# A change to a kernel

A Trainium2 kernel in raw Bass. Each change is traced through the code before it is run; then its result is given, and at the end why.

## The inputs

From the reference program:

~~~python
D_MODEL = 1024
BATCH = 1
SEQ = 128
DEPTH = 1
DEC_BATCH = 1
DEC_SEQ = 512
PAST_LEN = 128
GRID_W = 64
HEAD_DIM = 64
A_HEADS = 8
A_KV_HEADS = 2
A_WINDOW = 128
A_BLOCK = 128
B_HEADS = 8
NA_ROWS = 8
NA_COLS = 16
D_FF = -(-8 * D_MODEL // (3 * 256)) * 256
ROPE_BASE = 10000.0
RMS_EPS = 1e-6
NEG = -1e30
A_Q = A_HEADS * HEAD_DIM
A_KV = A_KV_HEADS * HEAD_DIM
B_W = B_HEADS * HEAD_DIM
D_IN = A_Q + 2 * A_KV + 3 * B_W + 2 * D_MODEL
SPLITS = [A_Q, A_Q + A_KV, A_Q + 2 * A_KV, A_Q + 2 * A_KV + B_W,
          A_Q + 2 * A_KV + 2 * B_W, A_Q + 2 * A_KV + 3 * B_W,
          A_Q + 2 * A_KV + 3 * B_W + D_MODEL]
kernel_name = "hybrid_dit_window_natten_prefix_step"
_drawn_inputs = setup_inputs
def setup_inputs(seed: int = 0) -> dict:
    key = jax.random.key(seed)
    ks = jax.random.split(key, 26)
    f32 = jnp.float32
    nrm = lambda k, s: jax.random.normal(k, s, dtype=f32)
    return {
        "x_prompt": nrm(ks[0], (BATCH, SEQ, D_MODEL)),
        "x_sample": nrm(ks[1], (DEC_BATCH, DEC_SEQ, D_MODEL)),
        "cache_a_k": nrm(ks[2], (DEC_BATCH, DEPTH, PAST_LEN, A_KV_HEADS, HEAD_DIM)),
        "cache_a_v": nrm(ks[3], (DEC_BATCH, DEPTH, PAST_LEN, A_KV_HEADS, HEAD_DIM)),
        "cache_b_k": nrm(ks[4], (DEC_BATCH, DEPTH, PAST_LEN, B_HEADS, HEAD_DIM)),
        "cache_b_v": nrm(ks[5], (DEC_BATCH, DEPTH, PAST_LEN, B_HEADS, HEAD_DIM)),
        "c": nrm(ks[6], (DEC_BATCH, D_MODEL)),
        "c_ctx": nrm(ks[7], (D_MODEL,)),
        "w_ada": nrm(ks[8], (DEPTH, D_MODEL, 6 * D_MODEL)) * (0.5 * D_MODEL ** -0.5),
        "b_ada": nrm(ks[9], (DEPTH, 6 * D_MODEL)) * 0.02,
        "g_attn": 1.0 + 0.05 * nrm(ks[10], (DEPTH, D_MODEL)),
        "w_in": nrm(ks[11], (DEPTH, D_MODEL, D_IN)) * D_MODEL ** -0.5,
        "q_norm_a": 1.0 + 0.05 * nrm(ks[12], (DEPTH, HEAD_DIM)),
        "k_norm_a": 1.0 + 0.05 * nrm(ks[13], (DEPTH, HEAD_DIM)),
        "q_norm_b": 1.0 + 0.05 * nrm(ks[14], (DEPTH, HEAD_DIM)),
        "k_norm_b": 1.0 + 0.05 * nrm(ks[15], (DEPTH, HEAD_DIM)),
        "sink_a": nrm(ks[16], (DEPTH, A_HEADS)),
        "rpb_b": 0.1 * nrm(ks[17], (DEPTH, B_HEADS, 2 * NA_ROWS - 1, 2 * NA_COLS - 1)),
        "w_out_a": nrm(ks[18], (DEPTH, A_Q, D_MODEL)) * A_Q ** -0.5,
        "w_out_b": nrm(ks[19], (DEPTH, B_W, D_MODEL)) * B_W ** -0.5,
        "w_o": nrm(ks[20], (DEPTH, D_MODEL, D_MODEL)) * D_MODEL ** -0.5,
        "g_ffn": 1.0 + 0.05 * nrm(ks[21], (DEPTH, D_MODEL)),
        "w_gate": nrm(ks[22], (DEPTH, D_MODEL, D_FF)) * D_MODEL ** -0.5,
        "w_up": nrm(ks[23], (DEPTH, D_MODEL, D_FF)) * D_MODEL ** -0.5,
        "w_down": nrm(ks[24], (DEPTH, D_FF, D_MODEL)) * D_FF ** -0.5,
    }
def setup_inputs(seed=0):
    import zlib
    import numpy as np
    out = dict(_drawn_inputs(seed))
    spreads = {}
    factors = {'cache_a_k': 7.559,
     'cache_a_v': 6.153,
     'cache_b_k': 5.789,
     'cache_b_v': 4.335,
     'q_norm_a': 8.0,
     'q_norm_b': 8.0,
     'sink_a': 64.0,
     'rpb_b': 8.0,
     'g_ffn': 3.932}
    for name, (base, spread) in spreads.items():
        noise = np.random.default_rng([zlib.crc32(name.encode()), seed]).standard_normal(out[name].shape)
        drawn = base * np.exp(spread * noise) if base else spread * noise
        out[name] = __import__('jax').numpy.asarray(drawn.astype(out[name].dtype))
    for name, factor in factors.items():
        out[name] = (out[name] * factor).astype(out[name].dtype)
    return out
~~~

## The kernel

This version passes the check below. Parts that the changes do not touch are left out, as marked.

~~~python
import numpy as np
import concourse.bass as bass
from concourse import mybir
from contextlib import ExitStack, contextmanager
P = 128
D_MODEL, D_FF = 1024, 2816
CTX, LAT = 128, 512
T = CTX + LAT
TH = T // 2
KT = D_MODEL // P
GRID_W, HD = 64, 64
ROWS = LAT // GRID_W
# ... lines 13 to 20 left out
RING = 4
N_QKV = 18
U_GATE = N_QKV
N_GATE = 8
N_GATE_ATT = 7
U_OUT = U_GATE + N_GATE
U_MERGE = U_OUT + 4
U_WO = U_MERGE + 12
# ... lines 29 to 33 left out
N_SEVEN = KT - SEVEN_N
def split_count(u):
    return u + 1 if u < U_SEVEN else u + 1 - 3 * N_SEVEN
def pe_count(u):
    if u < U_SEVEN:
        return u + 1
    if u < U_WO:
        return U_SEVEN + (u - U_SEVEN) // 3 + 1
    return u + 1 - 2 * N_SEVEN
SHIFT1, SCALE1, GATE1, SHIFT2, SCALE2, GATE2 = range(6)
# ... lines 44 to 51 left out
JOBS = []
# ... lines 53 to 62 left out
    i, half = tile_of(f)
# ... lines 64 to 68 left out
    return sum(f is None for _, f, _ in JOBS[:j])
# ... lines 70 to 82 left out
N_ADA2, ADA2_SLOTS = 4 * KT, 5
ADA2_OF = [0, 0, 0, 1, 2, 1, 1, 1, 1, 0, 0, 2, 2, 0, 1, 2, 2, 0]
ADA2_QKV = sum(ADA2_OF)
ADA2_A = 7
V_BADA, V_GATTN, V_GFFN, V_GAIN, V_SINK, N_VEC = 0, 48, 56, 64, 68, 76
C_IDENT, C_HEADS, C_ONE, C_SEL, C_COS, C_SIN, C_MASK, N_CONST = 0, 128, 130, 131, 133, 645, 1157, 1669
ADA_GRP, ADA_N = 4, 2 * P
QA, KA, QB, KB = 0, 4, 5, 9
N_QK = 13
# ... lines 92 to 97 stand in the diff
TR_QA, TR_KA, TR_QB, TR_KB, N_TR = 0, 5, 7, 12, 17
TURN_QA, TURN_QB, TURN_KB = [1, 2, 7, 3, 0], [5, 4, 6, 5, 4], [0, 1, 2, 0, 1]
ST_QA, ST_KA, ST_QB, ST_KB, N_STAT = 0, 40, 50, 90, 130
class Chain:
    def __init__(self, eng, sem):
        self.eng, self.sem, self.n, self.loop = eng, sem, 0, 0
    def mark(self, ins):
        ins.then_inc(self.sem, 1)
        self.n += 1
# ... lines 107 to 117 left out
def hybrid_dit_program(nc, x_t, c_t, w_ada1, w_ada, w_main, vecs, consts, cache_ka,
# ... lines 119 to 123 left out
    with ctx:
        def sb(name, shape, dt=F32, scope=ctx):
            return scope.enter_context(nc.sbuf_tensor(name, shape, dt))
        def sem(name):
            return ctx.enter_context(nc.semaphore(name))
        vec = sb("vec", [P, N_VEC])
        cst = sb("cst", [P, C_COS])
        mod = sb("mod", [P, 48 * 2])
        gain = sb("gain", [P, 2 * KT * 2])
        small = sb("small", [P, 64])
# ... lines 134 to 140 stand in the diff
        stat_sd = sb("stat_sd", [P, N_STAT])
        stat_r = sb("stat_r", [P, N_STAT])
        stage = sb("stage", [P, RING, 1024])
        w_hi = sb("w_hi", [P, RING, 1024], F32R)
        w_lo = sb("w_lo", [P, RING, 1024], F32R)
        h_hi = sb("h_hi", [P, KT, T], F32R)
        h_lo = sb("h_lo", [P, KT, T], F32R)
        s0 = ExitStack()
        scr = sb("scr", [P, 10 * T], scope=s0)
        def scr_tile(i):
            return scr[:, i * T:(i + 1) * T]
        sq = [scr_tile(i) for i in range(KT)]
        acc = scr_tile(2)
        rbc = scr_tile(3)
# ... lines 155 to 164 stand in the diff
        rope_s, rope_m = scr[:, 0:512], scr[:, 512:1024]
        ada_sb = [scr[:, 5760 + i * ADA_N:5760 + (i + 1) * ADA_N] for i in (0, 1)]
        ta, tb = scr_tile(0), scr_tile(1)
        ft_sb, ft_second = scr_tile(3), scr_tile(4)
        late, kept = scr_tile(4), [scr_tile(6 + i) for i in range(4)]
# ... lines 170 to 183 left out
        with ExitStack() as s1:
            x = sb("x", [P, KT * T], scope=s1)
            qk = sb("qk", [P, N_QK, T], scope=s1)
            va = sb("va", [P, 5, P], scope=s1)
            vb = sb("vb", [P, 4, 512], scope=s1)
            vbz = sb("vbz", [P, 2, 512], scope=s1)
# ... lines 190 to 192 left out
            cvb = sb("cvb", [P, 512], scope=s1)
            cossin = sb("cossin", [P, 2 * LAT], scope=s1)
            cos, sin = cossin[:, 0:LAT], cossin[:, LAT:2 * LAT]
# ... lines 196 to 207 stand in the diff
            junk_late = qk_flat[:, 2048:3072]
            ada1_st = ([qk[:, :, :].rearrange("p a t -> p (a t)")[:, i * 2048:(i + 1) * 2048] for i in range(4)]
                       + [vf[:, :, :].rearrange("p a t -> p (a t)")[:, 0:2048]])
# ... lines 211 to 238 left out
        ps = ctx.enter_context(nc.psum_tensor("ps", [P, 8, 512], F32))
        ident, heads1, one1 = cst[:, C_IDENT:C_IDENT + P], cst[:, C_HEADS:C_HEADS + 2], cst[:, C_ONE:C_ONE + 1]
        sel = cst[:, C_SEL:C_SEL + 2]
        def slot_ps(s):
            return ps[:, 2 * s:2 * s + 2, 0:TH]
        def halves(tile):
            return tile.rearrange("p (a b) -> p a b", a=2)
# ... lines 246 to 256 left out
        pool_set = sem("pool_set")
# ... lines 258 to 261 left out
        ada_dve = sem("ada_dve")
        mod1 = sem("mod1")
# ... lines 264 to 270 stand in the diff
        hi_done, lo_done, pe_unit = sem("hi_done"), sem("lo_done"), sem("pe_unit")
        act_read = sem("act_read")
# ... lines 273 to 275 left out
        cbc_moved = sem("cbc_moved")
# ... lines 277 to 279 left out
        bb_zero = sem("bb_zero")
        score_done, ttr_done, exp_done, norm_done, t_done, pt_done, pv_done, o_done = (
            sem(n) for n in ("score_done", "ttr_done", "exp_done", "norm_done", "t_done", "pt_done", "pv_done", "o_done"))
# ... lines 283 to 290 left out
        left_hi, left_lo, left_used = ({op: sem(f"{kind}_{op}") for op in LEFT} for kind in ("hi", "lo", "used"))
# ... lines 292 to 294 left out
        t_sum, t_hi_done, t_ready = sem("t_sum"), sem("t_hi_done"), sem("t_ready")
        p1_copied, c11_done, v_done, c22_done, c12_done, c21_done = (
# ... lines 297 to 304 stand in the diff
            if mixer == "A":
                k = qk[r, KA, :]
                if blk == 0:
                    return [(384, k[:, 0:CTX])]
                n = blk - 1
                keys = [k[:, CTX + 128 * (n - 1):CTX + 128 * n]] if n else []
# ... lines 311 to 324 left out
        def value_parts(mixer, t, blk, hh):
            lo = columns(mixer, t, blk)[0]
            if mixer == "A":
                c = slice(hh * HD, (hh + 1) * HD)
                if blk == 0:
                    return [(lo, P, va[:, 0, c])]
                n = blk - 1
                tiles = ([va[:, n, c]] if n else []) + [cva[:, c], va[:, n + 1, c]]
                tiles += [va[:, n + 2, c]] if n < 3 else []
                return [(lo + P * i, P, v) for i, v in enumerate(tiles)]
            c = slice(t * P + hh * HD, t * P + (hh + 1) * HD)
            if blk == 0:
                return [(0, P, vb[:, 0, c])]
            ctxp = [(0, P, cvb[:, c])]
            if blk == 1:
                return ctxp + [(192, P, vb[:, 1, c]), (64, P, vbz[:, 0, c])]
# ... lines 341 to 363 stand in the diff
        def ada2_slot(a):
            return a % ADA2_SLOTS if a < ADA2_QKV else 3 + a % 2 if a < ADA2_LATE else ADA2_SLOTS + (a - ADA2_LATE) % 2
        def ada2_unit(a):
            if a >= ADA2_LATE:
                return late_unit[(a - ADA2_LATE) % 2]
# ... lines 369 to 376 stand in the diff
            return 2 + k if k <= 2 else 6 + k % 2
        X_BY_SP, X_BY_ACT = (0, 2, 4, 5, 6, 7), (1, 3)
# ... lines 379 to 434 left out
        def _(sp):
# ... lines 436 to 493 left out
            def load_bias(t, j):
                sp.dma_start(bb[:, j, :, 128:384], rpb[t, j, :, :, :]).then_inc(bias_in[j], 16)
            for p in range(N_PAIRS):
                if p == 2 * ADA2_A:
                    sp.wait_ge(bb_zero, 1)
                    for j in range(4):
                        load_bias(0, j)
                mixer, t, blk = PAIRS[p]
                if mixer == "B" and blk and t < 3:
                    sp.wait_ge(ttr_done, 2 * p + 2)
                    load_bias(t + 1, blk - 1)
                if p == FIRST_B - 2:
                    load_ada2(ADA2_LATE)
# ... lines 507 to 516 stand in the diff
                if u == U_WO + RING:
# ... lines 518 to 539 left out
        @block.gpsimd
# ... lines 541 to 552 stand in the diff
                u, n = JOB_UNIT + 2 * j, job_half(j) * P
                pool.wait_ge(*unit_arrived(u + 1))
                pool.dma_start(left_stage("S1", j), w_main[u + 1, :, n:2 * n], accum_op=ALU.add).then_inc(s1_sum, 16)
# ... lines 556 to 563 left out
            def s2(j):
                pool.wait_ge(*sum_made("S1", j))
# ... lines 566 to 605 left out
        def _(act):
# ... lines 607 to 610 left out
            def h_tile(n, k, norm, cols):
# ... lines 612 to 615 left out
                for kind, part in ((0, slice(0, CTX)), (1, slice(max(cols.start, CTX), cols.stop))):
# ... lines 617 to 620 left out
                    ins = act.activation(h32[:, part], xn[k % 2][:, part], ACT.Identity,
                                         bias=mod[:, s:s + 1], scale=gain[:, g:g + 1])
# ... lines 623 to 748 left out
            for i in (3, 4):
# ... lines 750 to 787 stand in the diff
                    w = P // ROWS
# ... lines 789 to 818 stand in the diff
                act.activation(m_hi[:, n, :], gates[2 * n] if n < 4 else ta, ACT.Copy, scale=0.5).then_inc(mhi_done, 1)
            def gate_t_high(t):
                act.wait_ge(t_sum, t + 1)
                act.activation(gt_high[t], gt_full[t], ACT.Copy).then_inc(t_hi_done, 1)
            def gate_high(op, i):
# ... lines 824 to 826 left out
                act.activation(w_hi[:, slot, w], gate_stage(op, i), ACT.Copy).then_inc(left_hi[op], 1)
# ... lines 828 to 1050 left out
        def _(dve):
# ... lines 1052 to 1097 left out
            def ada2_part(a, v):
                if not v:
                    dve.wait_ge(ada2_in[ada2_slot(a)], ada2_arrived(a))
                ada_sum(a, 2 * KT + a, ada2_unit(a), v)
# ... lines 1102 to 1162 left out
            for u in range(3, N_QKV):
# ... lines 1164 to 1194 left out
                    rope_when(KA, TR_KA + 1)
                for _ in range(ADA2_OF[u]):
# ... lines 1197 to 1263 stand in the diff
                dve.wait_ge(yhi_done, k + 1)
                dve.tensor_tensor(y_lo[:, k, :], x[:, k * T:(k + 1) * T], y_hi[:, k, :].bitcast(F32),
                                  ALU.subtract).then_inc(y_ready, 1)
            split_lo(U_GATE + N_GATE_ATT + RING, (U_GATE + N_GATE_ATT) % RING)
# ... lines 1268 to 1277 stand in the diff
                    ins = dve.scalar_tensor_tensor(out=halves(dst), in0=halves(dst), scalar=1.0, in1=slot_ps(slot),
                                                   op0=ALU.add, op1=ALU.mult)
# ... lines 1280 to 1282 left out
            def merged_low(n):
                ga = gates[2 * n] if n < 4 else ta
                dve.wait_ge(mhi_done, n + 1)
                dve.scalar_tensor_tensor(out=m_lo[:, n, :], in0=ga, scalar=0.5, in1=m_hi[:, n, :].bitcast(F32),
                                         op0=ALU.mult, op1=ALU.subtract).then_inc(m_ready, 1)
# ... lines 1288 to 1337 left out
                dve.tensor_tensor(gate_stage("S1", i), gate_stage("A21", i), gate_stage("A22", i), ALU.add).then_inc(s1_own, 1)
# ... lines 1339 to 1341 left out
                dve.tensor_tensor(gate_stage("S2", i), gate_stage("S3", i), gate_stage("A22", i), ALU.add).then_inc(s2_own, 1)
# ... lines 1343 to 1352 left out
                dve.tensor_tensor(g_c11, gate_product("A12", i), g_p1, ALU.add).then_inc(c11_done, 1)
            def gate_u2_v(i):
                dve.wait_ge(left_used["S2"], i + 1)
                own.mark(dve.tensor_tensor(g_c21, gate_product("S2", i), g_p1, ALU.subtract))
                own.wait()
                dve.tensor_tensor(g_v, gate_product("S1", i), g_c21, ALU.add).then_inc(v_done, 1)
# ... lines 1359 to 1389 left out
            for i in range(N_SEVEN):
                more = i + 1 < N_SEVEN
# ... lines 1392 to 1431 left out
            for j in range(4):
                split_lo(U_WO + j + RING, (U_WO + j) % RING)
                dve.wait_ge(pe_unit, pe_count(U_WO + j))
                add_gated(j, j, GATE1).then_inc(dve_read, 1)
                dve.wait_ge(sq_done, KT + j + 1)
                if j == 1:
                    dve.tensor_tensor(acc, scr_tile(0), scr_tile(1), ALU.add).then_inc(sum2_done, 2)
                elif j > 1:
                    dve.wait_ge(sum2_done, j)
# ... lines 1441 to 1447 stand in the diff
                    dst = x[:, at + t0:at + t1]
                    ins = dve.scalar_tensor_tensor(out=dst, in0=ps[:, 2 * slot + half, t0:t1], scalar=mod[:, g:g + 1],
                                                   in1=dst, op0=ALU.mult, op1=ALU.add)
                ins.then_inc(x1_done, 1)
            def sum_half(half, n):
                i = 4 * half + n - 4
                dve.wait_ge(sq_done, KT + 4 + i + 1)
                dve.wait_ge(sum2_done, 4 + i)
                a = acc[:, half * TH:(half + 1) * TH]
                dve.tensor_tensor(a, a, sq2[i % 4], ALU.add).then_inc(sum2_done, 1)
# ... lines 1458 to 1505 left out
            def y_low(f):
                i, half = tile_of(f)
                end = TH if i < half else T
# ... lines 1509 to 1560 left out
                dve.tensor_tensor(left_stage("S1", j), left_stage("S1", j), left_stage("A22", j), ALU.add).then_inc(s1_own, 1)
# ... lines 1562 to 1564 left out
                dve.tensor_tensor(left_stage("S2", j), left_stage("A11", j), left_stage("S1", j), ALU.add).then_inc(s2_own, 1)
# ... lines 1566 to 1574 left out
                dve.tensor_tensor(by_half[:, H_C11, :], of_product("A12"), by_half[:, H_P1, :], ALU.add).then_inc(c11_done, 1)
            def u2_v_c12(j):
                dve.wait_ge(left_used["S2"], nth(j))
                own.mark(dve.tensor_tensor(by_half[:, H_U, :], of_product("S2"), by_half[:, H_P1, :], ALU.subtract))
                own.wait()
                dve.tensor_tensor(by_half[:, H_V, :], of_product("S1"), by_half[:, H_U, :], ALU.add).then_inc(v_done, 1)
# ... lines 1581 to 1682 left out
        def _(pe):
            def k_products(out, w_slot, wk, r_hi, r_lo, rk, start, stop):
                w = slice(wk * P, (wk + 1) * P)
                for n, (wt, rt) in enumerate(((w_hi, r_hi), (w_hi, r_lo), (w_lo, r_hi))):
                    for half in range(2):
                        ins = pe.matmul(out[:, half, :], wt[:, w_slot, w], rt[:, rk, half * TH:(half + 1) * TH],
                                        start=start and n == 0, stop=stop and n == 2)
                return ins
            def unit(slot, w_slot, r_hi, r_lo, nk=KT, before=None):
                for k in range(nk):
                    if before:
                        before(k)
                    ins = k_products(slot_ps(slot), w_slot, k, r_hi, r_lo, k, k == 0, k == nk - 1)
                return ins
# ... lines 1697 to 1851 left out
                turn_b(B_KB, i)
# ... lines 1853 to 1882 stand in the diff
                for c in range(len(parts[0])):
                    for hh in range(2):
# ... lines 1885 to 1922 stand in the diff
                    t = slice(TH, T) if op == "S4" else slice(0, TH)
                    return (h_hi, h_lo)[part][:, k + (0 if op == "A11" else 4), t]
                return (gt_high, gt_low)[part][("S1", "S2", "S3", "A22").index(op)][:, k, :]
# ... lines 1926 to 1932 stand in the diff
                for op in GATE_ORDER:
                    pe.wait_ge(*free[op])
                    pe.wait_ge(left_lo[op], i + 1)
                    if i == 0 and op not in ("A11", "A12", "S4"):
                        pe.wait_ge(t_ready, ("S1", "S2", "S3", "A22").index(op) + 1)
# ... lines 1938 to 1944 left out
            for n in range(KT):
# ... lines 1946 to 1951 stand in the diff
                    u = U_MERGE + 3 * (n - 4)
                    for m in range(2):
                        pe.wait_ge(lo_done, u + 1)
                        pe.wait_ge(dve_read, 3)
                        unit(2 + m, u % RING, h_hi, h_lo).then_inc(pe_unit, 1)
# ... lines 1957 to 1961 left out
                for k in range(KT):
                    if n < SEVEN_N:
                        if k == 0:
                            pe.wait_ge(lo_done, u + 1)
# ... lines 1966 to 1972 stand in the diff
                            pe.wait_ge(out_lo, 2 * (n - SEVEN_N) + k // 4 + 1)
                        slot, wk = 0, (k + 4) % 8
# ... lines 1975 to 1981 stand in the diff
            for j in (2, 3):
                pe.wait_ge(lo_done, split_count(U_WO + j))
                unit(j, (U_WO + j) % RING, m_hi, m_lo).then_inc(pe_unit, 1)
# ... lines 1985 to 1996 left out
            for half in range(2):
                for j in range(4):
                    if not half:
                        pe.wait_ge(lo_done, split_count(U_WO + 4 + j))
# ... lines 2001 to 2007 stand in the diff
            for half in range(2):
                for j in range(4):
                    if not half:
                        pe.wait_ge(lo_done, split_count(U_FFN + j))
# ... lines 2012 to 2014 left out
                    if half:
                        ins.then_inc(pe_unit, 1)
                    elif j == 1:
                        rms2_stats(1)
            for m in range(2):
                pe.wait_ge(lo_done, split_count(U_FFN + 4 + m))
# ... lines 2021 to 2057 left out
            for j in range(len(JOBS)):
                if j == 0:
                    free = dict(A11=(a32_done, 2), S1=(a32_done, 2), A12=(a32_done, 2), S4=(a32_done, 2),
                                S2=(silu_done, 3), S3=(silu_done, 3), A22=(a32_done, 3))
                else:
                    free = dict(A11=(p1_copied, nth(j - 1)), S1=(v_done, nth(j - 1)), A12=(c11_done, nth(j - 1)), S4=(c12_done, nth(j - 1)),
# ... lines 2064 to 2074 left out
def _main_units(w_in, w_out_a, w_out_b, w_o, w_gate, w_up, w_down):
    head_cols = np.arange(A_HEADS * HD).reshape(2, 4, HD).transpose(1, 0, 2).reshape(-1)
    win = _tiles(w_in)
    def rows(w, per):
# ... lines 2079 to 2097 left out
    half = HD // 4
# ... lines 2099 to 2130 left out
def kernel(x_prompt, x_sample, cache_a_k, cache_a_v, cache_b_k, cache_b_v, c, c_ctx, w_ada, b_ada, g_attn, w_in,
# ... lines 2132 to 2163 left out
    for name, v in arrays.items():
        arrays[name] = v = np.ascontiguousarray(v)
        args.append(nc.dram_tensor(name, v.shape, mybir.dt.from_np(v.dtype), kind="ExternalInput").ap())
    for name, shape in outs.items():
        args.append(nc.dram_tensor(name, shape, mybir.dt.from_np(f), kind="ExternalOutput").ap())
# ... lines 2169 to 2175 left out
~~~

## The check

Each version is built for the chip and then run in the instruction-level simulator with its race detector on. The run must end, and the outputs must be finite and agree with the reference within bounds. A version can fail by a data race, a semaphore race, a deadlock, NaN or inf, wrong values, a read of memory that it has not written, or a refusal by the build. The simulator fills memory that was never written with NaN and refuses most reads of bytes that still belong to an earlier tile.

## Change 1, to the kernel above

~~~diff
--- before.py
+++ after.py
@@ -92,6 +92,7 @@
 B_QA, B_KV, B_QB, B_KB, B_VB = range(5)
 BLOCKS = [(0, 4, 512), (4, 2, 256), (6, 4, 512), (10, 4, 512), (14, 4, 512)]
 N_ACC = 5 * len(BLOCKS)
+N_GATE_READ = 2 * N_GATE_ATT + 1
 BANKS = [3, 0, 1, 2, 5, 4, 6, 7]
 def acc_bank(b, i):
     return BANKS[(5 * b + i) % 8]
@@ -134,7 +135,7 @@
         eps, rms_sd, rms_r = small[:, 0:1], small[:, 1:6], small[:, 6:11]
         rms2_sd, rms2_r = small[:, 40:46], small[:, 46:52]
         nsink = small[:, 11:19]
-        nmax, rsum, rinv = (small[:, 20 + 4 * i:24 + 4 * i] for i in range(3))
+        nmax, rsum, rinv = small[:, 20:28], small[:, 28:36], small[:, 36:40]
         scale_b = sb("scale_b", [P, KT])
         csilu = sb("csilu", [P, 2 * KT * 2])
         cpad = sb("cpad", [P, KT, 32])
@@ -155,10 +156,8 @@
         xn = [scr_tile(4), scr_tile(5)]
         h32_first = [scr_tile(6), scr_tile(7)]
         sq2 = [scr[:, i * TH:(i + 1) * TH] for i in range(4)]
-        s_neg = [scr[:, i * 520:i * 520 + 513] for i in (0, 1)]
-        e_sb = [scr[:, 1040 + i * 520:1040 + i * 520 + 513] for i in (0, 1)]
-        p_sb = [scr[:, 2080 + i * 512:2080 + (i + 1) * 512] for i in (0, 1)]
-        pt_sb = [scr[:, 3104 + i * 512:3104 + (i + 1) * 512] for i in (0, 1)]
+        s_neg = [scr[:, i * 516 + 1:i * 516 + 514] for i in range(8)]
+        e_sb = [scr[:, i * 516:i * 516 + 513] for i in range(8)]
         qsq = [scr[:, 4096 + i * 512:4096 + (i + 1) * 512] for i in range(3)]
         ksq = scr[:, 1024:1024 + T]
         vst = scr[:, 4128:6176].rearrange("p (n d) -> p n d", n=4)
@@ -196,12 +195,16 @@
             amask = sb("amask", [P, 512], scope=s1)
             bb = sb("bb", [P, 4, 2, 384], scope=s1)
             vf = sb("vf", [P, 5, T], scope=s1)
-            gates = [scr_tile(7), scr_tile(8), scr_tile(9)] + [vf[:, i, :] for i in range(5)]
+            pt_end = sb("pt_end", [P, 768], scope=s1)
+            gates = [vf[:, 0, :], scr_tile(8), scr_tile(9), scr_tile(7)] + [vf[:, i, :] for i in range(1, 5)]
             bb_flat = bb[:, :, :, :].rearrange("p a b c -> p (a b c)")
             cbc, junk = bb_flat[:, 0:2048], bb_flat[:, 2048:3072]
             vf_flat = vf[:, :, :].rearrange("p a t -> p (a t)")
             tq = [vf_flat[:, i * 512:(i + 1) * 512] for i in range(5)]
             tka = vf_flat[:, 2560:3200]
+            pt_sb = dict(A=[[x[:, 2560:3072], pt_end[:, 0:512]], [vf_flat[:, 640:1152], vf_flat[:, 1152:1664]]],
+                         B=[[amask[:, 0:384], va[:, 1:4, :].rearrange("p a d -> p (a d)")],
+                            [pt_end[:, 0:384], pt_end[:, 384:768]]])
             qk_flat = qk[:, :, :].rearrange("p a t -> p (a t)")
             cbc_late = [qk_flat[:, 0:1024], cossin[:, :]]
             late_unit = [qk_flat[:, 1024:2048], vf_flat[:, 1920:2944]]
@@ -264,7 +267,7 @@
         mod2 = sem("mod2")
         sq_done = sem("sq_done")
         sum_done = sem("sum_done")
-        x1_done, sum2_done, wo_half = sem("x1_done"), sem("sum2_done"), sem("wo_half")
+        x1_done, sum2_done, first_half = sem("x1_done"), sem("sum2_done"), sem("first_half")
         rms_ss, rms_sqrt, rms_rec, rms_bc, rbc_done = (sem(n) for n in
                                                        ("rms_ss", "rms_sqrt", "rms_rec", "rms_bc", "rbc_done"))
         xn_done, h32_done, hhi_done, h_ready = (sem(n) for n in ("xn_done", "h32_done", "hhi_done", "h_ready"))
@@ -297,8 +300,11 @@
             sem(n) for n in ("p1_copied", "c11_done", "v_done", "c22_done", "c12_done", "c21_done"))
         dve_own = sem("dve_own")
         out_hi, out_lo, gate_s3_sum = sem("out_hi"), sem("out_lo"), sem("gate_s3_sum")
-        PAIRS = [(mixer, t, blk) for mixer in "AB" for t in range(4) for blk in range(5)]
+        PAIRS = [("A", t + j, (blk, (blk + 2) % 5 if blk < 2 else (0, 1, 4)[blk - 2])[j])
+                 for t in (0, 2) for blk in range(5) for j in range(2)]
+        PAIRS += [("B", t, blk) for t in range(4) for blk in range(5)]
         N_PAIRS = len(PAIRS)
+        N_STEPS = N_PAIRS // 2
         FIRST_B = N_PAIRS // 2
         def score_parts(mixer, t, blk, hh):
             r = slice(hh * HD, (hh + 1) * HD)
@@ -341,23 +347,15 @@
             if blk == 4:
                 return ctxp + [(128, P, vb[:, 3, c]), (192, P, vbz[:, 1, c])]
             return ctxp + [(128, P, vb[:, blk - 1, c]), (256, P, vb[:, blk, c])]
-        GATE_FIRST = 3
-        GATE_STEPS, due = [], 0
-        for p in range(N_PAIRS):
-            due += N_GATE_ATT * KT - GATE_FIRST
-            GATE_STEPS.append([])
-            while due >= N_PAIRS and GATE_FIRST + sum(map(len, GATE_STEPS)) < N_GATE_ATT * KT:
-                step = divmod(GATE_FIRST + sum(map(len, GATE_STEPS)), KT)
-                if step[1] == 0 and GATE_STEPS[-1]:
-                    break
-                GATE_STEPS[-1].append(step)
-                due -= N_PAIRS
-        def gate_steps(p):
-            return GATE_STEPS[p]
+        GATE_STEPS, CHUNKS = [], [(g, half, k) for g in range(N_GATE_ATT) for half in range(2) for k in range(KT)]
+        GATE_FIRST, CHUNKS = CHUNKS[:KT], CHUNKS[KT:]
+        for n in (4, 4, 8, 4, 4, 4, 4, 8, 4, 4) + (4, 4, 8, 4, 4, 8, 4, 4, 8, 8):
+            GATE_STEPS.append(CHUNKS[:n])
+            CHUNKS = CHUNKS[n:]
         SPLIT_HI_LATER, SPLIT_LO_LATER = 1, 2
         def ada2_sum(p):
-            n = p - 1 if p < FIRST_B else p - FIRST_B - 1 + 2 * ADA2_A
-            if p in (0, FIRST_B) or (p < FIRST_B and n >= 2 * ADA2_A) or n >= 2 * (N_ADA2 - ADA2_QKV):
+            n = p - 1 if p < FIRST_B - 1 else p - FIRST_B + 1 + 2 * ADA2_A
+            if p == 0 or (p < FIRST_B - 1 and n >= 2 * ADA2_A) or n >= 2 * (N_ADA2 - ADA2_QKV):
                 return None
             return ADA2_QKV + n // 2, n % 2
         ADA2_LATE = ADA2_QKV + ADA2_A
@@ -369,8 +367,10 @@
             return x[:, ada2_slot(a) * 1024:(ada2_slot(a) + 1) * 1024]
         def ada2_arrived(a):
             return 16 * sum(ada2_slot(b) == ada2_slot(a) for b in range(a + 1))
-        def gate_ended(p):
-            return next((g for g, k in gate_steps(p) if k == KT - 1), None) if p >= 0 else None
+        def half_ended(i):
+            return next(((g, half) for g, half, k in GATE_STEPS[i] if k == KT - 1), None) if i >= 0 else None
+        def gate_ended(i):
+            return half_ended(i)[0] if half_ended(i) and half_ended(i)[1] else None
         def grid_cols(tile):
             return tile[:, CTX:T].rearrange("p (c r) -> p r c", r=ROWS)
         def ada_bank(k):
@@ -507,10 +507,10 @@
                     load_ada2(ADA2_LATE + 1)
                 if ada2_sum(p) and ada2_sum(p)[1] and ada2_sum(p)[0] + 2 < (ADA2_LATE if p < FIRST_B else N_ADA2):
                     load_ada2(ada2_sum(p)[0] + 2)
-                g = gate_ended(p - SPLIT_LO_LATER)
+                g = gate_ended(p // 2 - SPLIT_LO_LATER) if p % 2 else None
                 if g is not None:
                     load_next(U_GATE + g + 2 * RING)
-            late = sum(gate_ended(p) is not None for p in range(N_PAIRS - SPLIT_LO_LATER, N_PAIRS))
+            late = sum(gate_ended(i) is not None for i in range(N_STEPS - SPLIT_LO_LATER, N_STEPS))
             for u in range(U_GATE + N_GATE_ATT - late + 2 * RING, U_WO):
                 load_next(u)
             for u in range(U_WO, JOB_UNIT):
@@ -541,12 +541,12 @@
         def _(pool):
             nc.gpsimd.memset(cpad[:, :, :], 0.0).then_inc(cpad_zero, 1)
             nc.gpsimd.memset(eps, RMS_EPS).then_inc(pool_set, 1)
-            nc.gpsimd.memset(vbz[0:64, :, :], 0.0).then_inc(pool_set, 1)
             pool.wait_ge(score_done, 2 * 10)
             pool.wait_ge(rope_done, 5)
             for v in range(2):
                 ins = nc.gpsimd.tensor_copy(cbc_late[v], cbc[:, v * D_MODEL:(v + 1) * D_MODEL])
             ins.then_inc(cbc_moved, 1)
+            nc.gpsimd.memset(vbz[0:64, :, :], 0.0).then_inc(pool_set, 1)
             pool.wait_ge(x1_done, 8)
             pool.dma_start(y_t.rearrange("p k t -> p (k t)"), x[:, :]).then_inc(x_out, 16)
             def s1(j):
@@ -750,38 +750,35 @@
                 take_turned(TR_KB + i, TURN_KB[i], KB, i, V_GAIN + 3)
             act.activation(small[:, 52:53], eps, ACT.Exp)
             take_vb()
-            def take_gate(g):
-                act.wait_ge(pe_unit, U_GATE + g + 1)
-                if g == 0:
+            def take_gate(g, half):
+                act.wait_ge(*((pe_unit, U_GATE + g + 1) if half else (first_half, g + 1)))
+                if g == 1:
                     act.wait_ge(v_out, 16 * ROWS)
                 if g >= 6:
                     act.wait_ge(ada_dve, N_ADA2)
-                act.activation(halves(gates[g]), slot_ps(3), ACT.Tanh, scale=0.5).then_inc(act_read, 1)
-            def exps(p):
+                act.activation(gates[g][:, half * TH:(half + 1) * TH], ps[:, 7, 0:TH], ACT.Tanh, scale=0.5).then_inc(act_read, 1)
+            def exp(p, hh):
                 mixer, t, blk = PAIRS[p]
                 lo, hi = columns(*PAIRS[p])
                 end = hi + 1 if mixer == "A" else hi
-                for hh in range(2):
-                    r = 2 * p + hh
-                    act.wait_ge(ttr_done, r + 1)
-                    if p:
-                        act.wait_ge(norm_done, r - 1)
-                    act.activation(e_sb[hh][:, lo:end], s_neg[hh][:, lo:end], ACT.Exp, bias=nmax[:, r % 4:r % 4 + 1],
-                                   scale=-1.0, accum_out=rsum[:, r % 4:r % 4 + 1]).then_inc(exp_done, 1)
-            def copy_pt(p):
-                for hh in range(2):
-                    r = 2 * p + hh
-                    act.wait_ge(t_done, r + 1)
-                    if p:
-                        act.wait_ge(pv_done, p)
-                    whole = len(value_parts(*PAIRS[p], hh)) * P
-                    act.activation(pt_sb[hh][:, 0:whole], ps[:, 2 + hh, 0:whole], ACT.Copy).then_inc(pt_done, 1)
+                r = 2 * p + hh
+                act.wait_ge(ttr_done, r + 1)
+                if p >= 4:
+                    act.wait_ge(norm_done, r - 7)
+                act.activation(e_sb[r % 8][:, lo:end], s_neg[r % 8][:, lo:end], ACT.Exp, bias=nmax[:, r % 8:r % 8 + 1],
+                               scale=-1.0, accum_out=rsum[:, r % 8:r % 8 + 1]).then_inc(exp_done, 1)
+            def copy_pt(p, hh):
+                act.wait_ge(t_done, 2 * p + hh + 1)
+                if p >= 2:
+                    act.wait_ge(pv_done, p - 1)
+                whole = len(value_parts(*PAIRS[p], hh)) * P
+                act.activation(pt_sb[PAIRS[p][0]][p % 2][hh][:, 0:whole], ps[:, 4 + hh, 0:whole], ACT.Copy).then_inc(pt_done, 1)
             def take_output(p):
                 mixer, t, blk = PAIRS[p]
-                act.wait_ge(pv_done, p + 1)
+                act.wait_ge(pv_done, p // 2 * 2 + 2)
                 tile = t if mixer == "A" else 4 + t
                 y = x[:, tile * T:(tile + 1) * T]
-                o = ps[:, 4 + p % 2, 0:P]
+                o = ps[:, 6, p % 2 * P:(p % 2 + 1) * P]
                 if mixer == "A" or blk == 0:
                     ins = act.activation(y[:, blk * P:(blk + 1) * P], o, ACT.Copy)
                 else:
@@ -789,30 +786,43 @@
                     dst = y[:, CTX:T].rearrange("p (r c) -> p r c", r=ROWS)[:, :, (blk - 1) * w:blk * w]
                     ins = act.activation(dst, o.rearrange("p (c r) -> p r c", r=ROWS), ACT.Copy)
                 ins.then_inc(o_done, 1)
-            exps(0)
+            exp(0, 0)
+            exp(0, 1)
             split_next(17)
-            exps(1)
-            for p in range(N_PAIRS):
-                copy_pt(p)
-                if p:
-                    take_output(p - 1)
-                if p + 2 < N_PAIRS:
-                    exps(p + 2)
-                if gate_ended(p) is not None:
-                    take_gate(gate_ended(p))
-                g = gate_ended(p - SPLIT_HI_LATER)
+            exp(1, 0)
+            exp(1, 1)
+            take_gate(0, 0)
+            for i in range(N_STEPS):
+                a, b = 2 * i, 2 * i + 1
+                more = i + 1 < N_STEPS
+                copy_pt(a, 0)
+                copy_pt(a, 1)
+                if more:
+                    exp(a + 2, 0)
+                copy_pt(b, 0)
+                copy_pt(b, 1)
+                if more:
+                    exp(a + 2, 1)
+                    exp(b + 2, 0)
+                if half_ended(i):
+                    take_gate(*half_ended(i))
+                if more:
+                    exp(b + 2, 1)
+                take_output(a)
+                take_output(b)
+                g = gate_ended(i - SPLIT_HI_LATER)
                 if g is not None:
                     split_hi(U_GATE + g + RING, (U_GATE + g) % RING)
-            take_output(N_PAIRS - 1)
-            for p in range(N_PAIRS - SPLIT_HI_LATER, N_PAIRS):
-                g = gate_ended(p)
+            for i in range(N_STEPS - SPLIT_HI_LATER, N_STEPS):
+                g = gate_ended(i)
                 if g is not None:
                     split_hi(U_GATE + g + RING, (U_GATE + g) % RING)
             act.wait_ge(out_kv, 64)
             for k in range(KT):
                 act.wait_ge(o_done, N_PAIRS)
                 act.activation(y_hi[:, k, :], x[:, k * T:(k + 1) * T], ACT.Copy).then_inc(yhi_done, 1)
-            take_gate(N_GATE_ATT)
+            act.wait_ge(pe_unit, U_GATE + N_GATE_ATT + 1)
+            act.activation(halves(gates[N_GATE_ATT]), slot_ps(0), ACT.Tanh, scale=0.5).then_inc(act_read, 1)
             split_hi(U_GATE + N_GATE_ATT + RING, (U_GATE + N_GATE_ATT) % RING)
             def merged_high(n):
                 act.wait_ge(m32_done, n + 1)
@@ -1197,67 +1207,77 @@
                     ada2_part(summed, 0)
                     ada2_part(summed, 1)
                     summed += 1
+            sink_of = {}
             def negate_scores(p):
                 mixer, t, blk = PAIRS[p]
                 lo, hi = columns(*PAIRS[p])
-                if mixer == "A" and blk == 0:
-                    for hh in range(2):
-                        head = t + 4 * hh
-                        dve.tensor_copy(s_neg[hh][:, 512:513], nsink[:, head:head + 1])
                 for hh in range(2):
                     r = 2 * p + hh
                     dve.wait_ge(score_done, r + 1)
+                    if p >= 4:
+                        dve.wait_ge(t_done, r - 7)
                     if mixer == "A":
                         col = ST_QA + 8 * blk + 2 * t + hh
                         head = t + 4 * hh
+                        if sink_of.get(r % 8) != head:
+                            sink_of[r % 8] = head
+                            dve.tensor_copy(s_neg[r % 8][:, 512:513], nsink[:, head:head + 1])
                         m0 = P if blk < 2 else 0
                         add, scale, init = amask[:, m0:m0 + hi - lo], stat_r[:, col:col + 1], nsink[:, head:head + 1]
                     else:
                         if blk and not hh:
                             dve.wait_ge(bias_in[blk - 1], 16 * (t + 1))
                         add, scale, init = bb[:, max(blk - 1, 0), hh, lo:hi], -1.0, BIG
-                    dve.tensor_tensor_reduce(out=s_neg[hh][:, lo:hi], in0=ps[:, hh, lo:hi], in1=add, scale=scale,
+                    dve.tensor_tensor_reduce(out=s_neg[r % 8][:, lo:hi], in0=ps[:, r % 4, lo:hi], in1=add, scale=scale,
                                              scalar=init, op0=ALU.add, op1=ALU.min,
-                                             accum_out=nmax[:, r % 4:r % 4 + 1]).then_inc(ttr_done, 1)
+                                             accum_out=nmax[:, r % 8:r % 8 + 1]).then_inc(ttr_done, 1)
             def normalise(p):
                 lo, hi = columns(*PAIRS[p])
-                q = 2 * p % 4
+                q, r = 2 * p % 4, 2 * p % 8
                 dve.wait_ge(exp_done, 2 * p + 2)
-                own.mark(dve.reciprocal(rinv[:, q:q + 2], rsum[:, q:q + 2]))
+                own.mark(dve.reciprocal(rinv[:, q:q + 2], rsum[:, r:r + 2]))
                 own.wait()
-                if p:
-                    dve.wait_ge(t_done, 2 * p)
                 for hh in range(2):
-                    dve.tensor_scalar(p_sb[hh][:, lo:hi], e_sb[hh][:, lo:hi], rinv[:, q + hh:q + hh + 1], None,
-                                      ALU.mult).then_inc(norm_done, 1)
+                    e = e_sb[r + hh][:, lo:hi]
+                    dve.tensor_scalar(e, e, rinv[:, q + hh:q + hh + 1], None, ALU.mult).then_inc(norm_done, 1)
+            def modulation2(p):
+                if not ada2_sum(p):
+                    return
+                ada2_part(*ada2_sum(p))
+                if ada2_sum(p) == (ADA2_LATE - 1, 1):
+                    dve.wait_ge(cbc_moved, 1)
+                    dve.wait_ge(ada_dve, ADA2_LATE)
+                    dve.memset(bb[:, :, :, 0:128], 0.0).then_inc(bb_zero, 1)
+                if ada2_sum(p) == (N_ADA2 - 1, 1):
+                    dve.wait_ge(ada_dve, N_ADA2)
+                    for v in range(2):
+                        at = 2 * KT * SCALE2 + v
+                        ins = dve.scalar_tensor_tensor(out=gain[:, 16 + v:32:2], in0=mod[:, at:at + 2 * KT - 1:2],
+                                                       scalar=1.0, in1=vec[:, V_GFFN:V_GFFN + KT], op0=ALU.add,
+                                                       op1=ALU.mult)
+                    ins.then_inc(mod2, 1)
             negate_scores(0)
-            normalise(0)
             negate_scores(1)
             split_lo(N_QKV - 1 + RING, (N_QKV - 1) % RING)
-            for p in range(N_PAIRS):
-                if p + 1 < N_PAIRS:
-                    normalise(p + 1)
-                if p + 2 < N_PAIRS:
-                    negate_scores(p + 2)
-                if ada2_sum(p):
-                    ada2_part(*ada2_sum(p))
-                    if ada2_sum(p) == (ADA2_LATE - 1, 1):
-                        dve.wait_ge(cbc_moved, 1)
-                        dve.wait_ge(ada_dve, ADA2_LATE)
-                        dve.memset(bb[:, :, :, 0:128], 0.0).then_inc(bb_zero, 1)
-                    if ada2_sum(p) == (N_ADA2 - 1, 1):
-                        dve.wait_ge(ada_dve, N_ADA2)
-                        for v in range(2):
-                            at = 2 * KT * SCALE2 + v
-                            ins = dve.scalar_tensor_tensor(out=gain[:, 16 + v:32:2], in0=mod[:, at:at + 2 * KT - 1:2],
-                                                           scalar=1.0, in1=vec[:, V_GFFN:V_GFFN + KT], op0=ALU.add,
-                                                           op1=ALU.mult)
-                        ins.then_inc(mod2, 1)
-                g = gate_ended(p - SPLIT_LO_LATER)
+            normalise(0)
+            normalise(1)
+            for i in range(N_STEPS):
+                a, b = 2 * i, 2 * i + 1
+                more = i + 1 < N_STEPS
+                if more:
+                    negate_scores(a + 2)
+                    negate_scores(b + 2)
+                modulation2(a)
+                if more:
+                    normalise(a + 2)
+                modulation2(b)
+                if more:
+                    normalise(b + 2)
+                g = gate_ended(i - SPLIT_LO_LATER)
                 if g is not None:
                     split_lo(U_GATE + g + RING, (U_GATE + g) % RING)
-            for p in range(N_PAIRS - SPLIT_LO_LATER, N_PAIRS):
-                g = gate_ended(p)
+            for i in range(N_STEPS - SPLIT_LO_LATER, N_STEPS):
+                g = gate_ended(i)
                 if g is not None:
                     split_lo(U_GATE + g + RING, (U_GATE + g) % RING)
             for k in range(KT):
@@ -1268,10 +1288,10 @@
             def merge(n):
                 if n < 4:
                     u, ga, gb, s = U_OUT + n, gates[2 * n], gates[2 * n + 1], (2, 0)[n % 2]
-                    read = N_ACC + N_GATE
+                    read = N_ACC + N_GATE_READ
                 else:
                     u, ga, gb, s = U_MERGE + 3 * (n - 4) + 2, ta, tb, (0, 2)[n % 2]
-                    read = N_ACC + N_GATE + 2 * (n - 3)
+                    read = N_ACC + N_GATE_READ + 2 * (n - 3)
                 dve.wait_ge(act_read, read)
                 dve.wait_ge(pe_unit, pe_count(u))
                 for dst, slot in ((ga, s), (gb, s + 1)):
@@ -1441,7 +1461,7 @@
                     dve.tensor_tensor(acc, acc, scr_tile(j % 2), ALU.add).then_inc(sum2_done, 1)
             def add_half(half, n):
                 slot = n - 4
-                dve.wait_ge(*((pe_unit, pe_count(U_WO + n)) if half else (wo_half, n - 3)))
+                dve.wait_ge(*((pe_unit, pe_count(U_WO + n)) if half else (first_half, N_GATE_ATT + n - 3)))
                 for t0, t1, kind in (((0, CTX, 0), (CTX, TH, 1)) if not half else ((0, TH, 1),)):
                     at = n * T + half * TH
                     g = (GATE1 * KT + n) * 2 + kind
@@ -1853,30 +1873,31 @@
             block_unit(B_VB, 3)
             def scores(p):
                 mixer, t, blk = PAIRS[p]
-                if p:
-                    pe.wait_ge(ttr_done, 2 * p)
+                if p >= 2:
+                    pe.wait_ge(ttr_done, 2 * p - 2)
                 parts = [score_parts(mixer, t, blk, hh) for hh in range(2)]
                 tile = (QA if mixer == "A" else QB) + t
                 for c in range(len(parts[0])):
                     for hh in range(2):
                         rows = slice(hh * HD, (hh + 1) * HD)
                         at, keys = parts[hh][c]
-                        ins = pe.matmul(ps[:, hh, at:at + keys.shape[1]], qk[rows, tile, blk * P:(blk + 1) * P], keys,
-                                        start=True, stop=True)
+                        ins = pe.matmul(ps[:, 2 * (p % 2) + hh, at:at + keys.shape[1]], qk[rows, tile, blk * P:(blk + 1) * P],
+                                        keys, start=True, stop=True)
                         if c == len(parts[0]) - 1:
                             ins.then_inc(score_done, 1)
             def transposes(p):
-                if p:
-                    pe.wait_ge(pt_done, 2 * p)
                 for hh in range(2):
-                    pe.wait_ge(norm_done, 2 * p + hh + 1)
+                    r = 2 * p + hh
+                    if p:
+                        pe.wait_ge(pt_done, r - 1)
+                    pe.wait_ge(norm_done, r + 1)
                     for c, (at, n, _) in enumerate(value_parts(*PAIRS[p], hh)):
-                        ins = pe.transpose(ps[0:n, 2 + hh, c * P:(c + 1) * P], p_sb[hh][:, at:at + n], ident)
+                        ins = pe.transpose(ps[0:n, 4 + hh, c * P:(c + 1) * P], e_sb[r % 8][:, at:at + n], ident)
                     ins.then_inc(t_done, 1)
             def outputs(p):
                 parts = [value_parts(*PAIRS[p], hh) for hh in range(2)]
                 if p >= 2:
-                    pe.wait_ge(o_done, p - 1)
+                    pe.wait_ge(o_done, p // 2 * 2)
                 if p == FIRST_B:
                     pe.wait_ge(v_in, 16 * 3)
                     pe.wait_ge(pool_set, 2)
@@ -1885,38 +1906,49 @@
                         if c == 0:
                             pe.wait_ge(pt_done, 2 * p + hh + 1)
                         _, n, v = parts[hh][c]
-                        ins = pe.matmul(ps[hh * HD:(hh + 1) * HD, 4 + p % 2, 0:P], v, pt_sb[hh][0:n, c * P:(c + 1) * P],
+                        ins = pe.matmul(ps[hh * HD:(hh + 1) * HD, 6, p % 2 * P:(p % 2 + 1) * P], v,
+                                        pt_sb[PAIRS[p][0]][p % 2][hh][0:n, c * P:(c + 1) * P],
                                         start=c == 0, stop=c == len(parts[0]) - 1)
                 ins.then_inc(pv_done, 1)
-            def gate_step(g, k):
+            def gate_chunk(g, half, k):
                 if k == 0:
-                    pe.wait_ge(lo_done, U_GATE + g + 1)
-                    pe.wait_ge(act_read, N_ACC + g)
-                ins = k_products(slot_ps(3), (U_GATE + g) % RING, k, h_hi, h_lo, k, k == 0, k == KT - 1)
+                    if not half:
+                        pe.wait_ge(lo_done, U_GATE + g + 1)
+                    pe.wait_ge(act_read, N_ACC + 2 * g + half)
+                w = slice(k * P, (k + 1) * P)
+                for n, (wt, rt) in enumerate(((w_hi, h_hi), (w_hi, h_lo), (w_lo, h_hi))):
+                    ins = pe.matmul(ps[:, 7, 0:TH], wt[:, (U_GATE + g) % RING, w], rt[:, k, half * TH:(half + 1) * TH],
+                                    start=k == 0 and n == 0, stop=k == KT - 1 and n == 2)
                 if k == KT - 1:
-                    ins.then_inc(pe_unit, 1)
+                    ins.then_inc(pe_unit if half else first_half, 1)
             pe.wait_ge(cache_in, 16 * 6)
             pe.wait_ge(rope_done, 5)
             pe.wait_ge(tr_used, N_TR)
             scores(0)
             pe.wait_ge(act_read, N_ACC)
-            for k in range(GATE_FIRST):
-                gate_step(0, k)
             scores(1)
-            for p in range(N_PAIRS):
-                transposes(p)
-                if p:
-                    outputs(p - 1)
-                if p + 2 < N_PAIRS:
-                    scores(p + 2)
-                for g, k in gate_steps(p):
-                    gate_step(g, k)
-            outputs(N_PAIRS - 1)
-            pe.wait_ge(pt_done, 2 * N_PAIRS)
+            for chunk in GATE_FIRST:
+                gate_chunk(*chunk)
+            scores(2)
+            scores(3)
+            for i in range(N_STEPS):
+                a, b = 2 * i, 2 * i + 1
+                n = len(GATE_STEPS[i]) // 2
+                transposes(a)
+                for chunk in GATE_STEPS[i][:n]:
+                    gate_chunk(*chunk)
+                transposes(b)
+                for chunk in GATE_STEPS[i][n:]:
+                    gate_chunk(*chunk)
+                outputs(a)
+                outputs(b)
+                if i + 2 < N_STEPS:
+                    scores(a + 4)
+                    scores(b + 4)
+            pe.wait_ge(ttr_done, 2 * N_PAIRS)
             g = N_GATE_ATT
             pe.wait_ge(lo_done, U_GATE + g + 1)
-            pe.wait_ge(act_read, N_ACC + g)
-            unit(3, (U_GATE + g) % RING, h_hi, h_lo).then_inc(pe_unit, 1)
+            unit(0, (U_GATE + g) % RING, h_hi, h_lo).then_inc(pe_unit, 1)
             pe.wait_ge(o_done, N_PAIRS)
             def gate_right(op, part, k):
                 if op in ("A11", "A12", "S4"):
@@ -1926,7 +1958,7 @@
             def gate_products(i):
                 n = SEVEN_N + i
                 if i == 0:
-                    free = {op: (act_read, N_ACC + N_GATE + 2) for op in ("A11", "S1", "A12", "S2")}
+                    free = {op: (act_read, N_ACC + N_GATE_READ + 2) for op in ("A11", "S1", "A12", "S2")}
                 else:
                     free = dict(A11=(c12_done, i), S1=(c22_done, i), A12=(c21_done, i), S2=(dve_read, n - 1))
                 free.update(S4=(dve_read, n), S3=(dve_read, n), A22=(dve_read, n))
@@ -1946,6 +1978,8 @@
                 s = (2, 0)[n % 2] if n < 4 else (0, 2)[n % 2]
                 if n < 4:
                     u = U_OUT + n
+                    if n == 1:
+                        pe.wait_ge(act_read, N_ACC + N_GATE_READ)
                     if n >= 2:
                         pe.wait_ge(dve_read, n - 1)
                 elif n < SEVEN_N:
@@ -1966,7 +2000,7 @@
                         if n == 0:
                             pe.wait_ge(y_ready, k + 1)
                             if k == 4:
-                                pe.wait_ge(act_read, N_ACC + N_GATE)
+                                pe.wait_ge(act_read, N_ACC + 2 * N_GATE_ATT)
                         slot, wk = u % RING, k
                     else:
                         if k % 4 == 0:
@@ -1975,7 +2009,7 @@
                     ins = k_products(slot_ps(s + k // 4), slot, wk, y_hi, y_lo, k, k % 4 == 0, k % 4 == 3)
                 ins.then_inc(pe_unit, 1)
             m_arrives = lambda k: pe.wait_ge(m_ready, k + 1)
-            pe.wait_ge(act_read, N_ACC + N_GATE + 8)
+            pe.wait_ge(act_read, N_ACC + N_GATE_READ + 8)
             pe.wait_ge(lo_done, split_count(U_WO + 1))
             pair((0, 1), (U_WO % RING, (U_WO + 1) % RING), m_hi, m_lo, KT, m_arrives)
             pe.wait_ge(dve_read, KT)
@@ -2001,7 +2035,7 @@
                         pe.wait_ge(dve_read, KT + j + 1)
                     middle = (lambda: rms2_stats(0)) if half and j == 0 else None
                     ins = half_unit(j, half, U_WO + 4 + j, m_hi, m_lo, middle=middle)
-                    ins.then_inc(pe_unit if half else wo_half, 1)
+                    ins.then_inc(pe_unit if half else first_half, 1)
                     if half and j == 0:
                         pe.wait_ge(x1_done, 2)
                         rms2_broadcast(0)
~~~

### Trace

1. Inventory, in diff order.
 - Constants: `N_GATE_READ` = 15. `nmax`/`rsum`/`rinv` become `small` 20:28, 28:36, 36:40.
 - `s_neg`/`e_sb`: eight slots of pitch 516, one column apart; `p_sb` goes.
 - `gates` reordered; `pt_end` added (3072 B); `pt_sb` spread over `x`, `vf`, `amask`, `va`, `pt_end`.
 - `wo_half` becomes `first_half`.
 - `PAIRS` interleaves two A values of `t`; `GATE_STEPS` counts half-unit chunks; `ada2_sum` shifts.
 - SP's gate loads go by step. The Pool memset of `vbz` moves behind `cbc_moved`.
 - ACT, DVE and PE loops take two pairs per step. Banks: scores 0-3, transposes 4-5, outputs 6, gates 7; the last gate uses slot 0.
 - `merge`, `add_half` and the unit waits get new counts.

2. `small`: `nsink` ends at 19 and `rms2_sd` starts at 40, so the three ranges fit. `rsum[r % 8]` is rewritten by `exp(p)` after `norm_done >= r-7`, which follows the reciprocal of pair p-4. For `rinv`, q = 2p%4 and only DVE touches it, with `own.wait()` between write and read.

3. Does `exp` destroy its own input? Input j sits at 516i+1+j and output j at 516i+j, so each write lands on an element already read in ascending order. ScalarE streams one element per cycle. The sink sits at offset 513, while `e_sb` ends at offset 512 and the next slot starts at 516. The sink therefore survives reuse, and `sink_of` rewrites it only when the head changes. For p = 0..9, slot r%8 always sees t = p%2 and stays constant; p = 10..13 rewrite all eight. Eight slots end at 4128, where `vst` begins.

4. Slot reuse: `negate_scores(4)` hh 0 has r=8 and waits `t_done >= 1`, the transpose that read slot 0. At p=39, hh 1, r=79 waits 72, which is r=71, the same slot. `normalise` works in place with identical input and output patterns, so a two-port mode reads and writes the same addresses.

5. Score banks: `2*(p%2)+hh` equals r%4. `scores(2)` waits `ttr_done >= 2`, which is pair 0, same banks. `scores(1)` now uses banks 2 and 3; `act_read >= N_ACC` and `tr_used >= N_TR` stand before it.

6. Transposes: bank 4+hh with `pt_done >= r-1`, the previous pair's copy of the same hh. ACT's order (a,0),(a,1),(b,0),(b,1) makes that count exact. Outputs: p=2 and p=3 both wait `o_done >= 2`, and `take_output(0)` waits `pv_done >= 2`, so PE and ACT never share bank 6. The second group's start clears bits, not the finished first group's data. hh 0 and 1 occupy different quadrants.

7. `pt_sb` reuse: `copy_pt(p)` waits `pv_done >= p-1`, which is pair p-2. At the switch, `copy_pt(20,1)` writes only `va[:,1]` (one part), while `outputs(19)` (A, t=3, blk 4) reads `va[:,3]` and `va[:,4]`. `pv_done >= 19` does not cover pair 19, but it covers pair 17, the last that reads `va[:,1]`. Its other wait, `t_done >= 42`, comes from `transposes(20)`, issued after `outputs(19)`. The Trainium skill's TensorE page says matmuls start and complete in program order, so pair 19 is covered too. `amask` is last read by `negate_scores(19)`, before the `norm_done` that `transposes(20)` needs. `pt_end[:,0:384]` is rewritten at p=21 behind `pv_done >= 20`.

8. Other overlays: `x[:, 2560:3072]` lies below ada slot 3 (3072). Slot 2 serves only a<16, summed before the attention loop. B's tile 4 is written first by `take_output(20)`, behind `pv_done >= 22`. `vf_flat[640:1664]` meets `gates[4]` and `gates[5]`, first written at step 12, when A is over. `late_unit[1]` starts at 1920. `gates[0]` covers `tq[0]` and part of `tq[1]`; it waits `first_half`, after PE's `tr_used`. `gates[1]`, `[2]` and `[3]` meet `vst`, and `g == 1` waits `v_out`.

9. Chunks: 8 first, then 48+56 = 104, total 112 = 7*2*8. Halves end at steps 1,2,4,6,7,9,11,12,14,15,17,18,19, always on a step boundary. Second halves: 1,4,7,11,14,17,19. Chunk (g,half,0) waits `N_ACC+2g+half`; the matching `take_gate` ran one step earlier.

10. Is there a cycle? Step 0: ACT's `take_gate(0,0)` needs only `GATE_FIRST`, and PE's (0,1,0) needs that read. Middle step i: DVE `negate_scores(2i+2)` needs transposes of step i-1; `exp` follows; `normalise` follows; PE reaches the next transposes. `outputs(2i)` needs `take_output` of step i-1, already in ACT's stream. At step 18, `take_gate(6,0)` needs `ada_dve` 32. `modulation2(36)` handles n=31 before `normalise(38)`, so DVE is not held by ACT's later `exp(39,1)`. No cycle in the printed waits.

11. Tail: PE waits `ttr_done >= 80`, then uses banks 0 and 1. The first `merge` product goes to slot 2, whose copies ended by `outputs(39)`'s `pt_done`. Slot 3 waits `o_done` 40 and `act_read` N_ACC+14. For n=1, slots 0 and 1 wait N_ACC+15, the last gate's read. `first_half` goes 7, then 8 for n=4: `7+n-3` = 8.

12. Pool: `score_done >= 20` covers pairs 0..9, still exactly t=0 and 1, so `cbc_late[0]` (0:1024) is free. `vbz` is needed only at `outputs(20)`, behind `pool_set >= 2`. Other `pool_set` waiters are among left-out lines.

13. SP: at p=18 `load_ada2(23)` writes `late_unit[0]`, `qk_flat[1024:2048]`, which contains QA tile 2, blk 4 (1792:1920). That block was pair 14; it is now pair 18. The visible `bb_zero` wait follows `negate_scores(17)` only, so it does not cover `scores(18)`. The body of `load_ada2` is left out, with any wait on `score_done`. This remains the open risk, with no printed line proving it either way. `junk_late` is written no earlier than `modulation2(19)`, after `negate_scores(21)`, so the K tile is free.

14. Weighing: every printed count and overlay closes, and the bank moves have matching waits. The riskiest new printed access is ACT's write into `va[:,1]` at p=20, closed by `pv_done >= 19` and also by `act.wait_ge(t_done, 2 * p + hh + 1)`. The remaining doubt is a race on `late_unit[0]` if the left-out load is not guarded through pair 18. The forecast is a pass, with a data race as the main alternative.

Verdict before the run: it passes the check (chance of passing: 68 in 100).

### Result

The version passed the check. It also gave the right result on a Trainium2 chip.

## Why change 1 passed

A near version deadlocked:

~~~text
DeadlockException: Deadlock detected!
simulate(): machine quiescent with 42 timeline(s) still parked — deadlock:
  core 0 I-1699: parked on SemWait { wait: SyncWait { sync_type: semaphore, id: 143, ant_name: Some("ada_dve"), wait_mode: sem_ge_imm, wait_value: Some(32), wait_reg: None }, receive_overhead_ns: 8 }
  core 0 I-251: parked on SemWait { wait: SyncWait { sync_type: semaphore, id: 161, ant_name: Some("lo_done"), wait_mode: sem_ge_imm, wait_value: Some(28), wait_reg: None }, receive_overhead_ns: 0 }
[cut]
~~~

From that version to this one:

~~~diff
--- before.py
+++ after.py
@@ -355,6 +355,6 @@
         SPLIT_HI_LATER, SPLIT_LO_LATER = 1, 2
         def ada2_sum(p):
-            n = p - 1 if p < FIRST_B else p - FIRST_B - 1 + 2 * ADA2_A
-            if p in (0, FIRST_B) or (p < FIRST_B and n >= 2 * ADA2_A) or n >= 2 * (N_ADA2 - ADA2_QKV):
+            n = p - 1 if p < FIRST_B - 1 else p - FIRST_B + 1 + 2 * ADA2_A
+            if p == 0 or (p < FIRST_B - 1 and n >= 2 * ADA2_A) or n >= 2 * (N_ADA2 - ADA2_QKV):
                 return None
             return ADA2_QKV + n // 2, n % 2
~~~

The weak place is ACT's step 18. There `take_gate(6, 0)` stands between `exp(39, 0)` and `exp(39, 1)`, and for `g >= 6` it runs `act.wait_ge(ada_dve, N_ADA2)`, which is 32.

The last sum is n = 31. In this version `n = p - FIRST_B + 1 + 2 * ADA2_A` is p - 5, so n = 31 falls at p = 36. DVE runs `modulation2(36)` in step 18 after `negate_scores(39)` and before `normalise(38)`. It needs no exp of pair 39, so the count reaches 32.

In the near version n was p - 7, so n = 31 fell at p = 38, in DVE's step 19. Before that DVE must finish `normalise(39)` of step 18, which waits `exp_done` >= 80. `exp(39, 1)` gives that count, but it is queued on ACT behind the gate's wait. ACT and DVE then wait on each other.

The message's `ada_dve` wait for 32 fits ACT's wait. The `lo_done` wait for 28 is likely a consequence: unit 27's low split (g = 5) is due in DVE's step 19. Its waiter is not identified by the message.

The rule comes from the code: each engine issues its stream in order, so a count awaited early on ACT must not depend on DVE work that needs a later ACT instruction.

The trace in hindsight. The forecast was right. Step 10 decided it: it placed `take_gate(6,0)` at step 18 and n=31 in `modulation2(36)` before `normalise(38)`, free of `exp(39,1)`, the exact loop that the near version closed.

One detail of step 12 is inexact: `outputs(20)` (B, t=0, blk 0) reads only `vb`, so `vbz` is first read at `outputs(21)`. The `pool_set >= 2` wait stands before both, so the conclusion holds. Recounted: `ADA2_QKV` is 16, the 8 + 104 chunks of step 9 make 112, and 42 in step 7 and 80 in step 11 hold.

Step 13 left a doubt on a load into `late_unit[0]` whose body is left out. The simulator pass shows no race reported there in that run; the printed lines do not show the guard, and the correct chip result does not prove the ordering. Step 12 also left other `pool_set` waiters open; the run did not fail on them.

To carry over. When a software-pipelined attention loop is regrouped into steps of two pairs, recompute at which step side work such as `ada2_sum` finishes, and check that the engine awaiting it does not hold, later in its own stream, an instruction that the producing engine needs first.
